# A change to a kernel

A Trainium2 kernel in Tile. Each change is traced through the code before it is run; then its result is given, and at the end why.

## The inputs

From the reference program:

~~~python
D_MODEL = 1024
BATCH = 1
SEQ = 128
DEPTH = 1
DEC_BATCH = 1
DEC_SEQ = 512
PAST_LEN = 256
GRID_W = 64
HEAD_DIM = 64
MIX_A = D_MODEL // 2
MIX_B = D_MODEL // 4
MIX_C = D_MODEL - MIX_A - MIX_B
N_HEADS_A = MIX_A // (2 * HEAD_DIM)
KEY_DIM_B = HEAD_DIM
VAL_DIM_B = HEAD_DIM
N_HEADS_B = MIX_B // VAL_DIM_B
N_HEADS_C = MIX_C // HEAD_DIM
N_KV_C = N_HEADS_C // 2
GQA_GROUP = N_HEADS_C // N_KV_C
D_FF = 4 * D_MODEL
Q_BLOCK = 128
CHUNK = 64
ROPE_THETA = 10000.0
ROPE_AXIS_PAIRS = HEAD_DIM // 4
ALPHA = (2 * DEPTH) ** 0.25
BETA = (8 * DEPTH) ** -0.25
LN_EPS = 1e-6
RMS_EPS = 1e-6
F_MIN = 1e-6
PROJ_SIZES = (MIX_A, MIX_A, MIX_A,
              N_HEADS_B * KEY_DIM_B, N_HEADS_B * KEY_DIM_B,
              N_HEADS_B * KEY_DIM_B,
              N_HEADS_B * VAL_DIM_B, N_HEADS_B * VAL_DIM_B,
              MIX_C, N_KV_C * HEAD_DIM, N_KV_C * HEAD_DIM)
N_IN = sum(PROJ_SIZES)
kernel_name = 'hybrid_diffusion_diffattn_hgrn2_gqa_step'
~~~

The reference program's inputs, by name, type and shape:

~~~text
x_prompt: float32 [1, 128, 1024]
x_sample: float32 [1, 512, 1024]
cache_a_k: float32 [1, 1, 256, 4, 2, 64]
cache_a_v: float32 [1, 1, 256, 4, 128]
cache_c_k: float32 [1, 1, 256, 2, 64]
cache_c_v: float32 [1, 1, 256, 2, 64]
state_b_fwd: float32 [1, 1, 4, 64, 64]
state_b_bwd: float32 [1, 1, 4, 64, 64]
c: float32 [1, 1024]
c_ctx: float32 [1024]
w_ada: float32 [1, 1024, 6144]
b_ada: float32 [1, 6144]
w_in: float32 [1, 1024, 3328]
w_out: float32 [1, 1024, 1024]
lam_q1: float32 [1, 64]
lam_k1: float32 [1, 64]
lam_q2: float32 [1, 64]
lam_k2: float32 [1, 64]
subln_g: float32 [1, 128]
lb_logits_fwd: float32 [1, 256]
lb_logits_bwd: float32 [1, 256]
gnorm_g: float32 [1, 64]
qnorm_g: float32 [1, 64]
knorm_g: float32 [1, 64]
ln1_g: float32 [1, 1024]
ln1_b: float32 [1, 1024]
ln2_g: float32 [1, 1024]
ln2_b: float32 [1, 1024]
w_ff1: float32 [1, 1024, 4096]
w_ff2: float32 [1, 4096, 1024]
~~~

## The kernel

This version passes the check below. Parts that the changes do not touch are left out, as marked.

~~~python
import itertools
import math
from contextlib import ExitStack
import numpy as np
import concourse.bass as bass
import concourse.tile as tile
from concourse import mybir
from concourse._compat import with_exitstack
F32 = mybir.dt.float32
F32R = mybir.dt.float32r
U8 = mybir.dt.uint8
AF = mybir.ActivationFunctionType
ALU = mybir.AluOpType
AX = mybir.AxisListType
PSUM = bass.MemoryType.PSUM
P = 128
# ... lines 17 to 28 left out
NF = DFF // P
HALF = NTOK // 2
# ... lines 31 to 53 left out
def hybrid_layer_kernel(ctx: ExitStack, tc: tile.TileContext, T):
    nc = tc.nc
    V, A, G, PE = nc.vector, nc.scalar, nc.gpsimd, nc.tensor
# ... lines 57 to 72 left out
    def split(hi, lo, src):
        A.copy(hi, src)
        V.tensor_tensor(lo, src, f32(hi), op=ALU.subtract)
    def wslots(name, src, cols, kper, row0=0, nslot=None, swap=False, pool=wp):
# ... lines 77 to 79 left out
        for s in range(nslot):
            raw = pool.tile([P, kper * n], F32, tag="wr", name=f"{name}_r{s}", bufs=NWR)
# ... lines 82 to 139 left out
    with ExitStack() as sctx:
# ... lines 141 to 191 left out
        def first_gemm(j, cols):
            for i in cols:
                h, l = (w[:, i * P : (i + 1) * P] for w in w01[j])
                for st, mv, first, last in ((h, xh, True, False), (h, xl, False, False), (l, xh, False, True)):
                    PE.matmul(acc[i][:, 0:384], st, mv[:, j, 0:384], start=first and j == 0, stop=last and j == NK - 1)
                    PE.matmul(acc[3 + i // 2][:, i % 2 * 256 : i % 2 * 256 + 256], st, mv[:, j, 384:NTOK],
                              start=first and j == 0 and i != 1, stop=last and j == NK - 1 and i > 0,
# ... lines 199 to 289 left out
    def lam_():
# ... lines 291 to 297 left out
        V.tensor_tensor(lam[:, 2:3], lam[:, 0:1], lam[:, 1:2], op=ALU.subtract)
# ... lines 299 to 311 left out
    V.tensor_tensor(lbt[:, 0, :], colc[:, 17:21], colc[:, 17:21], op=ALU.subtract)
# ... lines 313 to 315 left out
    V.tensor_tensor(lbt[:, 3, :], lbt[:, 2, :], lbt[:, 2, :], op=ALU.subtract)
# ... lines 317 to 354 left out
        V.tensor_tensor(q, q, t, op=ALU.mult)
# ... lines 356 to 378 left out
    def b_scores(h):
# ... lines 380 to 399 left out
        V.tensor_tensor(qhat, qhat, q, op=ALU.mult)
        khts = []
        for p0, npair in GROUPS:
# ... lines 403 to 431 left out
            for L in LEVELS:
# ... lines 433 to 435 left out
                V.tensor_tensor(d3, b3, b3[:, :, L : L + 1].to_broadcast([P, n // (2 * L), 2 * L]), op=ALU.subtract)
# ... lines 437 to 447 left out
            V.tensor_tensor(d3, b3, b3[:, :, 4:5].to_broadcast([P, n // 8, 8]), op=ALU.subtract)
# ... lines 449 to 518 left out
        V.tensor_tensor(sq, sq, g1, op=ALU.mult)
        V.tensor_tensor(o1, o1, sq, op=ALU.mult)
# ... lines 521 to 534 left out
        V.tensor_tensor(dst, dst, tmp, op=ALU.add)
# ... lines 536 to 561 left out
    def keys(g):
        tags = (("a_kd0", "a_kd1"), ("a_vh", "a_vl"))[g.par]
        g.k = [p1t(tags[m], [P, NKEY], F32R, name=f"k{m}{g.name}") for m in range(2)]
        for lo, n, srcs in ((0, NLAT, [z[:, g.kcol : g.kcol + P] for z in g.z[1:]]),
# ... lines 566 to 569 left out
            for m in range(2):
                r, o = slice(m * HD, (m + 1) * HD), slice((1 - m) * HD, (2 - m) * HD)
                A.copy(g.k[m][r, lo : lo + n], pk[r, 0:n])
                V.tensor_tensor(g.k[m][o, lo : lo + n], pk[r, 0:n], f32(g.k[m][r, lo : lo + n]), op=ALU.subtract)
    def queries(g, pairs):
        if not hasattr(g, "q"):
            g.q = {}
        for j, (col, ms) in enumerate(pairs):
# ... lines 578 to 580 left out
            for hf, (tag, m) in enumerate(ms):
# ... lines 582 to 588 left out
                V.scalar_tensor_tensor(ql[r], src, QSCALE, f32(qd[r]), op0=ALU.mult, op1=ALU.subtract)
# ... lines 590 to 599 left out
    def softmax_map(g, tag, t, sm, col, name):
        qd, ql, m = g.q[tag]
        ps = ps_s(f"pss{name}")
        qs = slice((t - 1) * P, t * P)
        for lo, n in ((0, 512), (512, 256)):
            PE.matmul(ps[:, lo : lo + n], qd[:, qs], g.k[m][:, lo : lo + n], start=True, stop=False)
            PE.matmul(ps[:, lo : lo + n], ql[:, qs], g.k[m][:, lo : lo + n], start=False, stop=True)
# ... lines 607 to 675 left out
        V.tensor_tensor(sm, sm, cvec, op=ALU.mult)
# ... lines 677 to 853 left out
        V.scalar_tensor_tensor(g, f32(g), lows, r, op0=ALU.mult, op1=ALU.add)
# ... lines 855 to 1002 left out
    V.tensor_tensor(b2, b2, sh2, op=ALU.add)
    right.close()
    out = ExitStack()
    wop = out.enter_context(tc.tile_pool(name="wop", bufs=1, side="right", reuse_waits="tile"))
    wo_raw = wop.tile([P, 2, 1024], F32, tag="wr", name="wo_raw")
    for i in (3, 0, 1, 2, 4):
        wop.tile([P, 2, 1024], F32R, tag=f"w{i}", name=f"wo_{i}")
    mparts, mpool = {}, {}
    for i, (lo, n) in enumerate(((384, 256), (0, 384))):
        mp = out.enter_context(tc.tile_pool(name=f"mxp{i}", bufs=1, side="right", reuse_waits="tile"))
        mpool[lo] = mp
        mparts[lo] = [mp.tile([P, NK, n], F32R, tag=f"mx{p}", name=f"mx{p}{lo}") for p in "hl"]
    for lo, n in ((0, 384), (384, 256)):
        for k in range(NK):
            split(mparts[lo][0][:, k], mparts[lo][1][:, k], mixed[:, blk[k], lo : lo + n])
    def mcols(k, t):
        h, l = mparts[0 if t < 3 else 384]
        c = t % 3 * P
        return (h[:, k, c : c + P], l[:, k, c : c + P])
    big.close()
    xnp = ctx.enter_context(tc.tile_pool(name="xnp", bufs=1, reuse_waits="tile"))
    xn = xnp.tile([P, NT, D], F32, tag="xn", name="xn")
    for t in range(NT):
        nc.gpsimd.dma_start(xn[:, t, :], T["x_prompt"] if t == 0 else T["x_sample"][(t - 1) * P : t * P, :])
    rowp = ctx.enter_context(tc.tile_pool(name="rowp", bufs=1, reuse_waits="tile"))
    stp = ctx.enter_context(tc.tile_pool(name="stp", bufs=1, reuse_waits="tile"))
    dram = ctx.enter_context(tc.tile_pool(name="hdram", bufs=1, space=bass.MemoryType.DRAM))
    stens = ctx.enter_context(ExitStack())
    sps = stens.enter_context(tc.tile_pool(name="stens", bufs=1, reuse_waits="tile"))
    psums = ctx.enter_context(ExitStack())
    fps = [psums.enter_context(tc.tile_pool(name="outps", bufs=8, space=PSUM, reuse_waits="tile"))]
    def ps_f(name):
        return fps[0].tile([P, 512], F32, tag="f", name=name)
    sums = {}
    def parts(*names):
        for n in names:
            t = sps.tile([P, 2, 4, HALF], F32R, tag=n, name=n)
            sums[n] = [t[:, 0], t[:, 1]]
    rawp = stens.enter_context(tc.tile_pool(name="quads", bufs=1, reuse_waits="tile"))
    raws = {(i, j): rawp.tile([P, 4, HALF], F32, tag=f"q{i}{j}", name=f"q{i}{j}") for j in range(2) for i in range(2)}
    def gate_rows(name, n, pss=None):
        out = []
        for v in range(2):
            row = rowp.tile([P, 512], F32, tag=f"row{v}", name=f"{name}{n}{v}")
            pm = pss[v] if pss else ps_f(f"psab{name}{n}{v}")
            PE.matmul(pm, sel[:, v * P : (v + 1) * P], grows[:, n * 512 : (n + 1) * 512], start=True, stop=True)
            A.copy(row, pm)
            out.append(row)
        return out
    def small(tag, shape, name, bufs=2):
        return rowp.tile(shape, F32, tag=tag, name=name, bufs=bufs)
    def residual(t, n, ps, grow, alpha):
        sl = slice(n * 512, (n + 1) * 512)
        g = grow[1 if t == 0 else 0]
        tmp = small("t2k", [P, 512], f"rt{alpha}{t}{n}", 3)
        V.tensor_tensor(tmp, ps, g, op=ALU.mult)
        if alpha is None:
            V.tensor_tensor(xn[:, t, sl], xn[:, t, sl], tmp, op=ALU.add)
        else:
            V.scalar_tensor_tensor(xn[:, t, sl], xn[:, t, sl], alpha, tmp, op0=ALU.mult, op1=ALU.add)
    stats = {}
    def half_stats(t, n, tagn):
        if n == 0:
            stats[t] = rowp.tile([P, 2, 6], F32, tag=f"bs{t}", name=f"bs{tagn}{t}")
        V.bn_stats(stats[t][:, n, :], xn[:, t, n * 512 : (n + 1) * 512])
    def mean_rstd(t, tagn):
        mv = small("mv", [P, 3], f"mv{tagn}{t}")
        V.bn_aggr(mv[:, 0:2], stats[t])
        A.activation(mv[:, 1:2], mv[:, 1:2], AF.Ln, bias=eps)
        A.activation(mv[:, 1:2], mv[:, 1:2], AF.Exp, scale=-0.5)
        V.tensor_scalar(mv[:, 2:3], mv[:, 0:1], -1.0, None, op0=ALU.mult)
        return mv[:, 2:3], mv[:, 1:2]
    def norm_stats(t):
        mv = small("mv", [P, 3], f"mva{t}")
        V.bn_aggr(mv[:, 0:2], stats[t])
        V.tensor_scalar(mv[:, 2:3], mv[:, 0:1], -1.0, None, op0=ALU.mult)
        return mv
    def normalize(t, mv):
        A.activation(mv[:, 1:2], mv[:, 1:2], AF.Ln, bias=eps)
        A.activation(mv[:, 1:2], mv[:, 1:2], AF.Exp, scale=-0.5)
# ... lines 1083 to 1090 stand in the diff
                PE.transpose(pst[t, q][:, k * P : (k + 1) * P], xn[:, t, kk * P : (kk + 1) * P], ident)
    def h2(t, q, *which):
        v = 1 if t == 0 else 0
        spans = ((0, 64, 0, 256), (64, 64, 1, 0)) if t == 2 else ((0, P, t // 3, t * P - t // 3 * HALF),)
        for o, n, th, c0 in (spans[i] for i in which or range(len(spans))):
# ... lines 1096 to 1102 stand in the diff
    def sum_hi(n, src, lo=0, hi=HALF):
        A.copy(sums[n][0][:, :, lo:hi], src[:, :, lo:hi])
    def sum_lo(n, src, lo=0, hi=HALF):
        V.tensor_tensor(sums[n][1][:, :, lo:hi], src[:, :, lo:hi], f32(sums[n][0][:, :, lo:hi]), op=ALU.subtract)
    NU = NF // 2
    U = {}
    class Unit:
        pass
    def load(u, pool, tag):
        g = U[u] = Unit()
        g.w = {}
        g.r = pool.tile([P, 2, 4, 2, P], F32, tag=tag, name=f"wf_r{u}")
        for i in range(2):
            nc.sync.dma_start(
                g.r[:, i].rearrange("p k c n -> p k (c n)"),
# ... lines 1118 to 1129 stand in the diff
        names, off = {1: (("b11",), 0), 2: (("b21", "b22"), 2), 3: (("t1", "t3", "t2", "t4"), 0)}[what]
        src = g.t if what == 3 else g.r[:, 0:1, :, 0, :] if what == 1 else g.r[:, 1].rearrange("p k c n -> p c k n")
        lo, hi = lo or 0, hi or len(names)
        if what == 3:
            h, l = f3[o][0][:, lo:hi], f3[o][1][:, lo:hi]
        elif what == 1 and u == 0:
            h, l = first_b11[:, 0:1], first_b11[:, 1:2]
        else:
            n = len(names)
            h, l = f12[o][:, off + lo : off + hi], f12[o][:, off + n + lo : off + n + hi]
        for i in range(lo, hi):
            g.w[names[i]] = (h[:, i - lo], l[:, i - lo])
        return h, l, src[:, lo:hi]
    def hi_(*a):
        h, l, src = part(*a)
        A.copy(h, src)
    def lo_(*a):
        h, l, src = part(*a)
        V.tensor_tensor(l, src, f32(h), op=ALU.subtract)
    def wo_weights(n):
        out = []
        for s in range(4):
            i = n * 4 + s
            w = wop.tile([P, 2, 1024], F32R, tag=f"w{i % NWS}", name=f"wo{n}_{s}")
            raw = wo_raw[:, i % 2]
            nc.sync.dma_start(raw.rearrange("p (k n) -> p k n", n=512),
                              T["w_out"][s * 256 : (s + 1) * 256, n * 512 : (n + 1) * 512].rearrange("(k p) n -> p k n", p=P))
            split(w[:, 0], w[:, 1], raw)
            out += [(w[:, 0, k * 512 : (k + 1) * 512], w[:, 1, k * 512 : (k + 1) * 512]) for k in range(2)]
        return out
    def wo_gemm(t, n, wk, bank="f"):
        ps = fps[0].tile([P, 512], F32, tag=bank, name=f"pswo{n}{t}")
        for k in range(NK):
            mm3(ps, mcols(k, t), wk[k], k == 0, k == NK - 1)
        return ps
    first_b11 = rawp.tile([P, 2, 4, P], F32R, tag="q10", name="b11_0")
    g1r = gate_rows("g1", 0)
    wk = wo_weights(0)
    for t in range(NT):
        ps = wo_gemm(t, 0, wk)
        residual(t, 0, ps, g1r, ALPHA)
        half_stats(t, 0, "a")
        if t == 0:
            load(0, sps, "s1")
            load(1, sps, "a22")
        if t == 2:
            b_sums(0, sps, "s2")
        if t == 3:
            b_sums(1, stp, "st")
            hi_(0, 1)
            lo_(0, 1)
    raws[1, 0] = rawp.tile([P, 4, HALF], F32, tag="q10", name="q10")
    region = ctx.enter_context(ExitStack())
    region.enter_context(tc.manual_schedule(engines={mybir.EngineType.PE, mybir.EngineType.Activation, mybir.EngineType.DVE, mybir.EngineType.SP}))
    wk = wo_weights(1)
    parts("a11", "a12")
    mvs = {}
    for t in range(NT):
        ps = wo_gemm(t, 1, wk, "y" if t == 4 else "f")
# ... lines 1189 to 1195 stand in the diff
        if 0 < t < 4:
            turn(t - 1)
# ... lines 1198 to 1215 stand in the diff
            sum_hi("a11", raws[0, 0], 0, 256)
            lo_(0, 2)
            normalize(2, mvs[2])
            sum_lo("a11", raws[0, 0], 0, 256)
            sum_hi("a12", raws[0, 1], 0, 256)
            sum_lo("a12", raws[0, 1], 0, 256)
        elif t == 3:
            h2(2, 0, 0)
            h2(2, 1, 0)
            sum_hi("a11", raws[0, 0], 256)
            normalize(3, mvs[3])
            sum_lo("a11", raws[0, 0], 256)
            sum_hi("a12", raws[0, 1], 256)
# ... lines 1229 to 1234 stand in the diff
        out = []
        for q in range(2):
            r = get(f"{nm}{q}")
            nc.gpsimd.dma_start(r, T[nm][:, q * 512 : (q + 1) * 512].to_broadcast([P, 512]))
            out.append(r)
        return out
    hid = {}
    def banks(u):
        U[u].ps = {b: fps[0].tile([P, 512], F32, tag=b, name=f"ps{b}{u}") for b in "xy"}
    def prod(u, b, sn, wn, start):
        ps = U[u].ps[b][:, 0:HALF]
        sh, sl = sums[sn]
        wh, wl = U[u].w[wn]
        for k in range(4):
            for i, (a_, b_) in enumerate(((wh, sh), (wh, sl), (wl, sh))):
                PE.matmul(ps, a_[:, k, :], b_[:, k, :], start=start and k == 0 and i == 0, stop=k == 3 and i == 2,
                          skip_group_check=True)
    def keep(u, i):
        t = kept[:, (3 * u + i - 1) % 6, :]
        A.copy(t, U[u].ps["x"][:, 0:HALF])
        setattr(U[u], f"s{i}", t)
    def relu2(v, src, on_act):
        if on_act:
            A.activation(v, src, AF.Relu)
            A.activation(v, v, AF.Square)
        else:
            V.scalar_tensor_tensor(v, src, 0.0, src, op0=ALU.max, op1=ALU.mult)
    def out_sum(u, b, s, j, th, on_act):
        g = U[u]
        v = st[:, u % 2, j, th * HALF : (th + 1) * HALF]
        V.tensor_tensor(v, g.ps[b][:, 0:HALF], s, op=ALU.add)
        relu2(v, v, on_act)
    def m1(u):
        prod(u, "x", "a11", "b11", True)
    def m2(u):
        prod(u, "y", "a12", "b21", True)
    def m6(u):
        prod(u, "x", "s2", "t2", False)
    def m5(u):
        U[u].ps["z"] = fps[0].tile([P, 512], F32, tag="z", name=f"psz{u}")
        prod(u, "z", "s1", "t1", True)
    def m7(u):
        prod(u, "x", "s3", "t3", False)
    def m4(u):
        prod(u, "x", "a22", "t4", False)
    def m3(u):
        prod(u, "z", "s4", "b22", False)
    def c11(u):
# ... lines 1283 to 1291 stand in the diff
    parked = {}
    def store(u, j):
        i = 2 * u + j
        t = st[:, u % 2, j, :]
        if i < NF - 4:
            parked[i] = dram.tile([P, NTOK], F32, tag=f"hd{i}", name=f"hd{i}")
            nc.gpsimd.dma_start(parked[i], t)
        else:
            hid[i] = t
    def gate2(i, tag):
        r = wop.tile([P, 2, 4, 256], F32, tag=tag, name=f"wad2{i}")
        c0 = 5 * D + i * 256
        for h in range(2):
            nc.sync.dma_start(r[:, h], T["w_ada"][h * 512 : (h + 1) * 512, c0 : c0 + 256].rearrange("(k p) n -> p k n", p=P))
        return lambda: gate_part(c0, None, small("t2k", [P, 512], f"adar2{i}", 3)[:, 0:256], i,
                                 [r[:, h, k] for h in range(2) for k in range(4)],
                                 fps[0].tile([P, 512], F32, tag="f", name=f"psadag2{i}"))
    s1r, s2r, s3r = (wop.tile([P, 4, HALF], F32, tag=f"w{i}", name=f"s{i + 1}r") for i in range(3))
    def sums12(lo, hi):
        c = slice(lo, hi)
        V.tensor_tensor(s1r[:, :, c], raws[1, 0][:, :, c], raws[1, 1][:, :, c], op=ALU.add)
        V.tensor_tensor(s2r[:, :, c], s1r[:, :, c], raws[0, 0][:, :, c], op=ALU.subtract)
# ... lines 1314 to 1340 stand in the diff
    sum_lo("s2", s2r, 192)
    parts("s1")
    sum_hi("s1", s1r)
# ... lines 1344 to 1349 stand in the diff
    keep(0, 2)
    m5(0)
    V.tensor_tensor(s3r, raws[0, 0], raws[1, 0], op=ALU.subtract)
    sums["s3"] = [rawp.tile([P, 4, HALF], F32R, tag=f"q{i}0", name=f"s3{i}") for i in range(2)]
    sum_hi("s3", s3r)
    lo_(1, 3, 0, 2)
    lo_(1, 2, 1, 2)
    m6(1)
    keep(1, 2)
    m5(1)
    sum_lo("s3", s3r)
    lo_(1, 3, 3, 4)
    m7(0)
    parts("a22")
    sum_hi("a22", raws[1, 1])
    sum_lo("a22", raws[1, 1])
    hi_(2, 1)
    hi_(2, 2, 0, 1)
    keep(0, 3)
    m7(1)
# ... lines 1370 to 1377 stand in the diff
    m4(0)
    m4(1)
# ... lines 1380 to 1401 stand in the diff
        split(gh, gl, rows_)
        wall.extend([p[:, i] for p in w] for i in range(2))
        hall.extend((gh[:, i], gl[:, i]) for i in range(2))
    def ff2_raw(dst, i, n):
        nc.sync.dma_start(dst, T["w_ff2"][i * P : (i + 2) * P, n * 512 : (n + 1) * 512].rearrange("(k p) n -> p k n", p=P))
    def rows2(ap):
        return ap[:, 0 : 2 * NTOK].rearrange("p (i n) -> p i n", n=NTOK)
    wall, hall = [], []
    for u in range(2, NU):
        more = u + 1 < NU
        gate = None
        banks(u)
        if u + 2 < NU:
            load(u + 2, wop, f"w{u % 2}")
        elif more:
            raw0 = wop.tile([P, 2, 512], F32, tag="w0", name="wg0_r")
            ff2_raw(raw0, NF - 4, 0)
        m1(u)
        keep(u, 1)
        if u > 2:
            c22(u - 1)
        if more:
            b_sums(u + 1, wop, "w2")
            hi_(u + 1, 1)
        else:
            early = sps.tile([P, 1024 + 2 * NTOK], F32, tag="a11", name="early")
            raw1 = early[:, 0:1024].rearrange("p (k n) -> p k n", n=512)
            ff2_raw(raw1, 0, 0)
            for i in range(2):
                nc.sync.dma_start(early[:, 1024 + i * NTOK : 1024 + (i + 1) * NTOK], parked[i])
        if u > 2:
            m4(u - 1)
            c21(u - 1)
            m3(u - 1)
        if more:
            lo_(u + 1, 1)
            hi_(u + 1, 2)
            if u > 2:
                c12(u - 1)
            lo_(u + 1, 2)
            hi_(u + 1, 3)
        else:
            c12(u - 1)
            f = f12[0].rearrange("p a k n -> p a (k n)")
            pair((f[:, 0:2], f[:, 2:4]), *(rows2(f3[0][i].rearrange("p a k n -> p (a k n)")) for i in range(2)), raw0, st[:, 0])
        m2(u)
        c11(u)
        m6(u)
        keep(u, 2)
        if more:
            lo_(u + 1, 3)
            if 8 <= u < 12:
                gate = gate2(u - 8, f"w{(u + 1) % 2}")
        else:
            w1 = wop.tile([P, 4, 512], F32R, tag="w1", name="wg0_p")
            gs = [wop.tile([P, 2, NTOK], F32R, tag=f"w{i}", name=f"g0_{i}") for i in (2, 0)]
            pair((w1[:, 0:2], w1[:, 2:4]), *gs, raw1, rows2(early[:, 1024:]))
        m5(u)
        m7(u)
        keep(u, 3)
        if gate:
            gate()
    acc = [fps[0].tile([P, 512], F32, tag=b, name=f"psy0{t}") for t, b in enumerate("ffxyz")]
    def pair_gemm(t, m):
        for i in (m, m + 1):
            mm3(acc[t], [p[:, t * P : (t + 1) * P] for p in hall[i]], wall[i], i == 0, False)
    c22(NU - 1)
    pair_gemm(0, 0)
    m4(NU - 1)
    c21(NU - 1)
    pair_gemm(1, 0)
    m3(NU - 1)
    c12(NU - 1)
    for t in range(2, NT):
        pair_gemm(t, 0)
    for t in range(NT):
        pair_gemm(t, 2)
    out.close()
    stens.close()
    hp = ctx.enter_context(tc.tile_pool(name="hidp", bufs=1, reuse_waits="tile"))
    ep = ctx.enter_context(tc.tile_pool(name="ep", bufs=1, side="right", reuse_waits="tile"))
    for tag in ("wh1", "wl1", "wr1", "wr0", "wh0", "wl0", "gh0", "gl0", "gh1", "gl1", "gh2", "gl2", "gh3", "gl3",
                "wh2", "wl2", "gh4", "gl4", "gh5", "gl5", "wh3", "wl3", "gh6", "gl6", "gh7", "gl7", "wh4", "wl4"):
        ep.tile([P, NTOK] if tag[0] == "g" else [P, 2, 512], F32 if tag[1] == "r" else F32R, tag=tag, name=f"{tag}_")
    order = [NF - 4, NF - 3] + list(range(NF - 4)) + [NF - 2, NF - 1]
    for i in range(NF - 8):
        hid[i] = hp.tile([P, NTOK], F32, tag=f"hid{i}", name=f"hidb{i}")
    l1 = [[hp.tile([P, NTOK], F32, tag=f"hid{NF - 8 + 2 * i + q}", name=f"{nm}{q}")[:, 0:512] for q in range(2)]
          for i, nm in enumerate(("ln1_g", "ln1_b"))]
    def alpha_rows(s):
        if s == 0:
            for i, nm in enumerate(("ln1_g", "ln1_b")):
                for q in range(2):
                    nc.gpsimd.dma_start(l1[i][q], T[nm][:, q * 512 : (q + 1) * 512].to_broadcast([P, 512]))
        elif s == 4:
            for i in range(2):
                for q in range(2):
                    A.mul(l1[i][q], l1[i][q], ALPHA)
        elif 4 < s < 5 + 2 * NT:
            t, q = divmod(s - 5, 2)
            sl = slice(q * 512, (q + 1) * 512)
            V.tensor_tensor(xn[:, t, sl], xn[:, t, sl], l1[0][q], op=ALU.mult)
            V.tensor_tensor(xn[:, t, sl], xn[:, t, sl], l1[1][q], op=ALU.add)
        elif s == 5 + 2 * NT:
            for i in range(NF - 8, NF - 4):
                hid[i] = hp.tile([P, NTOK], F32, tag=f"hid{i}", name=f"hidb{i}")
    ws, gs = itertools.count(), itertools.count()
    for n in range(2):
        last = NF - 8
        if n:
            psums.close()
            fps[0] = ctx.enter_context(tc.tile_pool(name="endps", bufs=8, space=PSUM, reuse_waits="tile"))
            acc = [ps_f(f"psy{n}{t}") for t in range(NT)]
            wall, hall = [], []
        for m, i in enumerate(order):
            if n == 0 and m < 4:
                continue
            if i % 2 == 0:
                w = next(ws)
                raw = ep.tile([P, 2, 512], F32, tag=f"wr{w % NWR}", name=f"wg{n}_{i}r")
                nc.sync.dma_start(raw, T["w_ff2"][i * P : (i + 2) * P, n * 512 : (n + 1) * 512].rearrange("(k p) n -> p k n", p=P))
                wk = [ep.tile([P, 2, 512], F32R, tag=f"w{p}{w % NWS}", name=f"wg{n}_{i}{p}") for p in "hl"]
                split(*wk, raw)
            if n == 0 and i in parked:
                nc.sync.dma_start(hid[i], parked[i])
# ... lines 1527 to 1532 stand in the diff
            hall.append((hh, hl))
            if m < last:
                for t in range(NT):
                    ts_ = slice(t * P, (t + 1) * P)
                    mm3(acc[t], (hh[:, ts_], hl[:, ts_]), wall[m], m == 0, False)
        if n == 0:
# ... lines 1539 to 1545 stand in the diff
        for t in range(NT):
            ts_ = slice(t * P, (t + 1) * P)
            for m in range(last, NF):
                mm3(acc[t], (hall[m][0][:, ts_], hall[m][1][:, ts_]), wall[m], False, m == NF - 1)
            residual(t, n, acc[t], g2r, None)
            half_stats(t, n, "b")
            if n == 1:
                nmu, rstd = mean_rstd(t, "b")
                for q in range(2):
                    sl = slice(q * 512, (q + 1) * 512)
                    V.scalar_tensor_tensor(xn[:, t, sl], xn[:, t, sl], nmu, l2[0][q], op0=ALU.add, op1=ALU.mult)
                for q in range(2):
                    sl = slice(q * 512, (q + 1) * 512)
                    V.scalar_tensor_tensor(xn[:, t, sl], xn[:, t, sl], rstd, l2[1][q], op0=ALU.mult, op1=ALU.add)
                    dst = T["y_prompt"] if t == 0 else T["y_sample"][(t - 1) * P : t * P, :]
                    nc.sync.dma_start(dst[:, sl], xn[:, t, sl])
_SHAPES = {
    "x_prompt": (128, 1024), "x_sample": (512, 1024),
    "cache_a_k": (256, 512), "cache_a_v": (256, 512), "cache_c_k": (256, 128), "cache_c_v": (256, 128),
    "state_b_fwd": (4, 64, 64), "state_b_bwd": (4, 64, 64), "c": (8, 128), "c_ctx": (8, 128),
    "w_ada": (1024, 6144), "b_ada": (1, 6144), "w_in": (1024, 3328), "w_out": (1024, 1024),
    "lam_q1": (1, 64), "lam_k1": (1, 64), "lam_q2": (1, 64), "lam_k2": (1, 64), "subln_g": (1, 128),
    "lb_logits_fwd": (4, 64), "lb_logits_bwd": (4, 64), "gnorm_g": (1, 64), "qnorm_g": (1, 64),
    "knorm_g": (1, 64), "ln1_g": (1, 1024), "ln1_b": (1, 1024), "ln2_g": (1, 1024), "ln2_b": (1, 1024),
    "w_ff1": (1024, 4096), "w_ff2": (4096, 1024),
}
_OUTS = [
    ("y_prompt", (128, 1024), (1, 128, 1024)), ("y_sample", (512, 1024), (1, 512, 1024)),
    ("new_a_k", (128, 512), (1, 1, 128, 4, 2, 64)), ("new_a_v", (128, 512), (1, 1, 128, 4, 128)),
    ("new_c_k", (128, 128), (1, 1, 128, 2, 64)), ("new_c_v", (128, 128), (1, 1, 128, 2, 64)),
    ("new_state_fwd", (4, 64, 64), (1, 1, 4, 64, 64)), ("new_state_bwd", (4, 64, 64), (1, 1, 4, 64, 64)),
]
def _constants():
    f = np.float32
    grid = 64
    row = np.repeat(np.arange(NLAT // grid, dtype=f), grid)
    col = (np.arange(NLAT) % grid).astype(f)
    inv = (f(10000.0) ** (-np.arange(16, dtype=f) / f(16))).astype(f)
    ang = np.concatenate([row[:, None] * inv, col[:, None] * inv], axis=-1).astype(f)
    c, s = np.cos(ang).astype(f), np.sin(ang).astype(f)
    cd = np.repeat(c, 2, axis=1)
    sd = np.stack([-s, s], axis=-1).reshape(NLAT, HD)
    def lay(a):
        return np.ascontiguousarray(a.reshape(4, P, HD).transpose(1, 0, 2).reshape(P, 4 * HD))
    i = np.arange(CH)
    si, ti = i[:, None], i[None, :]
    m = [si // 16 == ti // 16, (si // 8 == ti // 8) & (si < ti), (si // 8 == ti // 8) & (si > ti), si == ti]
    masks = np.tile(np.stack(m, axis=1).astype(f).reshape(CH, 4 * CH), (2, 1))
    scanm = np.ones((P, NTOK), f)
    scanm[:, ::CH] = 0.0
    return {"k_ident": np.eye(P, dtype=f), "k_rope_c": lay(cd), "k_rope_s": lay(sd), "k_masks": masks,
            "k_scanm": scanm}
def kernel(**inputs):
    import concourse.bacc as _bacc
    from concourse.bass_utils import run_bass_kernel_spmd as _run
    nc = _bacc.Bacc("TRN2", target_bir_lowering=False, num_devices=1)
    arrays, aps = {}, {}
    def add(name, a):
        a = np.ascontiguousarray(a)
        arrays[f"in_{name}"] = a
        aps[name] = nc.dram_tensor(f"in_{name}", a.shape, mybir.dt.from_np(a.dtype), kind="ExternalInput").ap()
    for name, shape in _SHAPES.items():
        add(name, np.asarray(inputs[name]).reshape(shape))
    add("b_ada8", np.asarray(inputs["b_ada"]).reshape(48, 128))
    add("ln1_g8", np.asarray(inputs["ln1_g"]).reshape(8, 128))
    add("ln1_b8", np.asarray(inputs["ln1_b"]).reshape(8, 128))
    for name, a in _constants().items():
        add(name, a)
    for name, shape, _ in _OUTS:
        aps[name] = nc.dram_tensor(f"out_{name}", shape, F32, kind="ExternalOutput").ap()
    with tile.TileContext(nc) as tc:
        hybrid_layer_kernel(tc, aps)
    r = _run(nc, [arrays], core_ids=[0])
    return tuple(r.results[0][f"out_{name}"].reshape(full) for name, _, full in _OUTS)
~~~

## The check

Each version is built for the chip and then run in the instruction-level simulator with its race detector on. The run must end, and the outputs must be finite and agree with the reference within bounds. A version can fail by a data race, a semaphore race, a deadlock, NaN or inf, wrong values, a read of memory that it has not written, or a refusal by the build. The simulator fills memory that was never written with NaN and refuses most reads of bytes that still belong to an earlier tile. Tile gives a tile its slot at its first write; tiles of one tag take their slots in the order in which the code first writes them, while other ready work may be reordered; a deadlock over slots is found when the kernel is built. The race detector takes semaphore waits and drains, with what follows from them, as order. Queue order serves between TensorE's matmuls and transposes, except in the row-tile case below; on another engine it does not order a compute instruction's write after an earlier compute instruction's read, whatever the distance. It also counts as data races, when nothing orders them, two engines on one PSUM bank and 32-partition quadrant, reads included; two matmuls from different row tiles of one tiling mode into one bank and quadrant; and two Pool instructions in which different Q7 cores both read or both write the same 16 partitions, the cores being counted from each operand's start partition. A wait on an engine's compute instruction covers its earlier compute instructions. Most reads of SBUF or PSUM bytes last written under another tensor's name are refused, padding included.

## Change 1, to the kernel above

~~~diff
--- before.py
+++ after.py
@@ -1083,8 +1083,8 @@
         A.mul(mv[:, 2:3], mv[:, 2:3], mv[:, 1:2])
         A.activation(xn[:, t, :], xn[:, t, :], AF.Identity, scale=mv[:, 1:2], bias=mv[:, 2:3])
     pst = {}
-    def turn(t, bank="f"):
-        for q in range(2):
+    def turn(t, bank="f", qs=(0, 1)):
+        for q in qs:
             pst[t, q] = fps[0].tile([P, 512], F32, tag=bank, name=f"psh{t}{q}")
             for k in range(4):
                 kk = q * 4 + k
@@ -1096,7 +1096,7 @@
             for k in range(4):
                 kk = q * 4 + k
                 dst, src = raws[th, q][:, k, c0 : c0 + n], pst[t, q][:, k * P + o : k * P + o + n]
-                if q:
+                if q and t:
                     V.tensor_scalar(dst, src, a2[:, kk, v : v + 1], b2[:, kk, v : v + 1], op0=ALU.mult, op1=ALU.add)
                 else:
                     A.activation(dst, src, AF.Identity, scale=a2[:, kk, v : v + 1], bias=b2[:, kk, v : v + 1])
@@ -1118,12 +1118,17 @@
                 T["w_ff1"][i * 512 : (i + 1) * 512, u * 256 : (u + 1) * 256].rearrange("(k p) n -> p k n", p=P),
             )
     def b_sums(u, pool, tag):
+        b_sums3(u, pool, tag)
+        b_sum4(u)
+    def b_sums3(u, pool, tag):
         g = U[u]
         r = g.r
         g.t = t = pool.tile([P, 4, 4, P], F32, tag=tag, name=f"wf_t{u}")
         V.tensor_tensor(t[:, 0:2], r[:, :, :, 1, :], r[:, 0].rearrange("p k c n -> p c k n"), op=ALU.subtract)
         V.tensor_tensor(t[:, 2], r[:, 1, :, 1, :], t[:, 0], op=ALU.subtract)
-        V.tensor_tensor(t[:, 3], r[:, 1, :, 0, :], t[:, 2], op=ALU.subtract)
+    def b_sum4(u):
+        g = U[u]
+        V.tensor_tensor(g.t[:, 3], g.r[:, 1, :, 0, :], g.t[:, 2], op=ALU.subtract)
     f12, f3 = [None] * 2, [None] * 2
     def part(u, what, lo=None, hi=None):
         g, o = U[u], u % 2
@@ -1189,7 +1194,7 @@
         if t == 3:
             psums.close()
             fps[0] = psums.enter_context(tc.tile_pool(name="ffps", bufs=2, space=PSUM, reuse_waits="tile"))
-            for b in "xzyf":
+            for b in "xzfy":
                 fps[0].tile([P, 512], F32, tag=b, name=f"ps_{b}")
         if t == 0:
             g1r = gate_rows("g1", 1)
@@ -1198,18 +1203,18 @@
         if t == 2:
             f12 = [mpool[0].tile([P, 6, 4, P], F32R, tag=f"mx{p}", name=f"wf12{p}") for p in "hl"]
             hi_(0, 2)
-            lo_(0, 3)
         residual(t, 1, ps, g1r, ALPHA)
         half_stats(t, 1, "a")
         mvs[t] = norm_stats(t)
         if t == 0:
             normalize(0, mvs[0])
+            f3[0] = [wop.tile([P, 4, 4, P], F32R, tag=tag, name=f"wf3{p}0") for p, tag in (("h", "wr"), ("l", "w3"))]
+            hi_(0, 3)
         elif t == 1:
             h2(0, 0)
             h2(0, 1)
             normalize(1, mvs[1])
-            f3[0] = [wop.tile([P, 4, 4, P], F32R, tag=tag, name=f"wf3{p}0") for p, tag in (("h", "wr"), ("l", "w3"))]
-            hi_(0, 3)
+            lo_(0, 3)
         elif t == 2:
             h2(1, 0)
             h2(1, 1)
@@ -1229,6 +1234,7 @@
             sum_lo("a12", raws[0, 1], 256)
             hi_(1, 1)
             hi_(1, 2, 0, 1)
+            h2(2, 1, 1)
     f3[1] = [mpool[384].tile([P, 4, 4, P], F32R, tag=f"mx{p}", name=f"wf3{p}1") for p in "hl"]
     kept = wop.tile([P, 6, HALF], F32, tag="w4", name="kept")
     def l_rows(nm, get):
@@ -1283,9 +1289,10 @@
         out_sum(u, "y", U[u].s1, 0, 0, False)
     def c22(u):
         out_sum(u, "z", U[u].s3, 1, 1, False)
-    def c21(u):
+    def c21(u, last=True):
         relu2(st[:, u % 2, 0, HALF:NTOK], U[u].ps["x"][:, 0:HALF], True)
-        store(u, 0)
+        if last:
+            store(u, 0)
     def c12(u):
         out_sum(u, "z", U[u].s2, 1, 0, True)
         store(u, 1)
@@ -1314,27 +1321,26 @@
     banks(0)
     banks(1)
     m1(0)
-    keep(0, 1)
+    turn(3, qs=(1,))
+    m2(0)
     h2(2, 0, 1)
+    turn(3, qs=(0,))
     lo_(1, 1)
-    h2(2, 1, 1)
-    m2(0)
-    turn(3)
-    normalize(4, mvs[4])
-    m1(1)
-    turn(4, "z")
     h2(3, 1)
     lo_(1, 2, 0, 1)
+    normalize(4, mvs[4])
+    turn(4, "z")
+    h2(3, 0)
+    h2(4, 0)
+    h2(4, 1)
+    m1(1)
     m2(1)
-    h2(3, 0)
+    keep(0, 1)
     keep(1, 1)
     sums12(0, 192)
-    h2(4, 0)
-    h2(4, 1)
-    hi_(1, 3, 2, 3)
     parts("s2")
     sum_hi("s2", s2r, 0, 192)
-    hi_(1, 3, 0, 2)
+    hi_(1, 3, 2, 3)
     sums12(192, HALF)
     sum_lo("s2", s2r, 0, 192)
     sum_hi("s2", s2r, 192)
@@ -1344,6 +1350,7 @@
     sum_lo("s1", s1r)
     load(2, wop, "w0")
     lo_(1, 3, 2, 3)
+    hi_(1, 3, 0, 2)
     hi_(1, 3, 3, 4)
     hi_(1, 2, 1, 2)
     m6(0)
@@ -1370,8 +1377,8 @@
     V.tensor_tensor(s2r, raws[0, 1], s2r, op=ALU.subtract)
     sums["s4"] = [rawp.tile([P, 4, HALF], F32R, tag=f"q{i}1", name=f"s4{i}") for i in range(2)]
     st = stp.tile([P, 2, 2, NTOK], F32, tag="st", name="st")
+    sum_hi("s4", s2r)
     c11(0)
-    sum_hi("s4", s2r)
     sum_lo("s4", s2r)
     load(3, wop, "w1")
     keep(1, 3)
@@ -1380,22 +1387,24 @@
     c21(0)
     c22(0)
     m3(0)
-    c11(1)
+    c21(1, False)
     c22(1)
-    c21(1)
     lo_(2, 1)
     m3(1)
+    b_sums3(2, wop, "w2")
+    hi_(2, 3, 2, 3)
+    lo_(2, 3, 2, 3)
     lo_(2, 2, 0, 1)
     c12(0)
-    b_sums(2, wop, "w2")
-    hi_(2, 3, 2, 3)
-    lo_(2, 3, 2, 3)
     hi_(2, 3, 0, 2)
+    c11(1)
+    store(1, 0)
     lo_(2, 3, 0, 2)
+    b_sum4(2)
     hi_(2, 3, 3, 4)
+    c12(1)
     lo_(2, 3, 3, 4)
     hi_(2, 2, 1, 2)
-    c12(1)
     lo_(2, 2, 1, 2)
     def pair(w, gh, gl, raw, rows_):
         split(w[0], w[1], raw)
@@ -1527,6 +1536,8 @@
             g = next(gs)
             hh, hl = (ep.tile([P, NTOK], F32R, tag=f"g{p}{g % 8}", name=f"g{p}{n}{i}") for p in "hl")
             split(hh, hl, hid[i])
+            if n == 0 and m == 20:
+                g2r = gate_rows("g2", 0, [fps[0].tile([P, 512], F32, tag=b, name=f"psabg2{b}") for b in "xy"])
             if n == 0 and m >= 8:
                 alpha_rows(m - 8)
             wall.append([p[:, i % 2] for p in wk])
@@ -1539,7 +1550,8 @@
             for i in range(2):
                 nc.sync.dma_start(hid[i], parked[i])
             region.close()
-        g2r = gate_rows("g2", n, [fps[0].tile([P, 512], F32, tag=b, name=f"psabg2{b}") for b in "xy"] if n == 0 else None)
+        else:
+            g2r = gate_rows("g2", n)
         if n == 1:
             l2 = [l_rows(nm, lambda name, i=i: hp.tile([P, NTOK], F32, tag=f"hid{2 * i + int(name[-1])}", name=name)[:, 0:512])
                   for i, nm in enumerate(("ln2_g", "ln2_b"))]
~~~

### Trace

1. Hunks in order.
- `turn` takes `qs`; it allocates `pst[t, q]` only for the listed halves.
- `h2` sends t=0, q=1 to ACT instead of DVE (PSUM `pst[0,1]` to `raws[0,1]`).
- `b_sums` is split into `b_sums3` (`g.t[:, 0:3]`) and `b_sum4` (`g.t[:, 3]`).
- PSUM tag order of "ffps" becomes x, z, f, y, 2 banks each.
- `f3[0]` and `hi_(0, 3)` move to t=0 and `lo_(0, 3)` to t=1 (wop tags "wr", "w3").
- `h2(2, 1, 1)` moves into t=3 (`raws[1,1]`, columns 0:64).
- `c21` gets `last`; `store` becomes optional.
- The block after `banks(1)` is reordered: `turn(3)` in two halves, `keep(0,1)` late, `m2(0)` early.
- `hi_(1,3,0,2)` moves later; `sum_hi("s4")` goes before `c11(0)`.
- The tail of units 0 to 2 is reordered, with `c11(1)` and `store(1,0)` late.
- `gate_rows("g2", 0)` moves to m=20 of the n=0 loop (tags x, y, row0, row1).

2. `turn` and `h2`. The default `qs=(0, 1)` keeps other callers the same. For t=0, `if q and t` is false, so `A.activation(dst, src, AF.Identity, scale=..., bias=...)` runs with [P,1] SBUF operands, the form q=0 already has. ScalarE may read PSUM and write SBUF. Both forms compute a·x+b. Closed.

3. Bank order. `wo_gemm(3, 1)` takes its bank from the closed pool's 8 banks before `psums.close()`, and `residual(3, ...)` reads it later. Could `turn(2)` in the new "f" banks be stuck behind a reader that needs `turn(2)`? Counting old tiles in order: gate rows 0,1; first GEMMs 2 to 6; then ps 7, gate 0,1, ps 2, `pst[0,*]` 3,4, ps 5, `pst[1,*]` 6,7, ps 0. If slots rotate, f is now banks 4,5, last held by `pst[0,1]` and ps(2), whose readers are at t=1 and t=2. Tag y is on 6,7, held by `pst[1,*]`, read at t=2. Even if an overlap fell on ps(3), `residual(3)` needs only `wo_gemm(3)`. No cycle for any slot choice.

4. `f3[0]` at t=0. Who still uses "wr" and "w3"? "wr" is `wo_raw`, [P,2,1024], 2048 floats; `f3` is 4·4·128 = 2048. Its last readers are the splits in `wo_weights(1)`, before the loop. NWS is left out, but the tags declared are w0 to w4, so `i % NWS` with 5 gives w4, w0, w1, w2 for i=4..7. A value of 4 would put i=7 in w3, read by `wo_gemm(4, 1)`; the old version's `lo_(0, 3)` at t=2 would then block DVE ahead of `residual(2)`, which feeds the transposes PE must run before `wo_gemm(4)`. That version passes, so w3 is `wo0_3`, read only in the first loop. The source `U[0].t` comes from `b_sums(0, sps, "s2")` in the first loop. `hi_` at t=0 writes before `lo_` at t=1 reads. Closed.

5. `h2(2, 1, 1)` at t=3. The span is (64, 64, 1, 0), so q=1 on DVE writes `raws[1,1][:, k, 0:64]` from `pst[2,1]`, written by `turn(2)` earlier in the same trip. Does it disturb `first_b11`? That is tag "q10", while `raws[1,1]` is "q11". The q=0 twin, `h2(2, 0, 1)`, is the first write of the new q10 tile and still follows `m1(0)`, the reader of `first_b11`. This closes by the tags.

6. The f slots at `turn(3, qs=(1,))`. There are two slots, held by `pst[2,0]` and `pst[2,1]`. `pst[2,1]` has had its last read at t=3; `pst[2,0]` is still to be read by `h2(2, 0, 1)`, two calls further on. A free-slot choice gives the second at once. If slots rotate instead, PE waits for ACT's `h2(2, 0, 1)`, which needs `turn(2)` and, through q10, `m1(0)`; both precede on PE. ACT has nothing queued ahead of it that needs `m2(0)`, since `keep(0, 1)` moved later. `turn(3, qs=(0,))` follows `h2(2, 0, 1)`. No cycle either way.

7. The queues through that block.
- PE: m1(0), turn3 q1, m2(0), turn3 q0, turn4, m1(1), m2(1).
- ACT: h2(2,0,1), normalize(4), h2(3,0), h2(4,0), keep(0,1), keep(1,1).
- DVE: lo_(1,1), h2(3,1), lo_(1,2,0,1), h2(4,1), sums12.

`turn(4, "z")` needs `normalize(4)`, written before it; that needs `norm_stats(4)` from the loop. m1(1) needs `hi_(1,1)` from t=3 and `lo_(1,1)`; m2(1) needs `lo_(1,2,0,1)`. All point backwards.

Columns: `h2(3)` writes 64:192 and `h2(4)` writes 192:320 of `raws[1,*]`; with 0:64 from t=2 all 320 exist before the sums.

8. Does late `keep(0, 1)` lose a partial? The x bank of unit 0 holds m1 until `m6(0)` adds to it; `keep(0, 1)` still precedes `m6(0)`. m1(1) opens with `start` in the other x slot, and the Trainium skill's PSUM page limits the clear of the bits to the bank of the output. `U[0].s1` is set before `c11(0)`. y slots: the t=4 GEMM, psy0, psy1; psy1 needs `residual(4)`, already issued. z: `pst[4,0]` and `pst[4,1]` are read by `h2(4,*)` before m5(0). Closed.

9. Unit 1 pieces. Index order is t1, t3, t2, t4. `hi_(1,3,2,3)` precedes `lo_(1,3,2,3)`; `hi_(1,3,0,2)` now precedes `m6(0)`, and `lo_(1,3,0,2)` comes after `m5(0)`. m6(1) uses t2 and m5(1) uses t1, both ready. "st" is taken from `wf_t1` at `c11(0)`, after all hi/lo readers of `U[1].t`. `sum_hi("s4")` only reads the finished `s2r` and writes q01/q11, whose earlier readers precede. Closed.

10. Tail. `c21(1, False)` writes `st[:, 1, 0, HALF:]`; `c11(1)` writes `st[:, 1, 0, 0:HALF]`; then `store(1, 0)` sends both halves, i=2 < 28. `c22(1)` reads z before `m3(1)` adds to it; `c12(1)` reads after and stores row 1 with both halves done. Nothing between overwrites psy1.

11. `b_sums3(2, wop, "w2")` takes `s3r`'s slot; its readers `sum_hi/lo("s3")` are earlier. `hi_/lo_(2,3,2,3)` and `(2,3,0,2)` read only `t[:, 0:3]`. Is `t[:, 3]` read unwritten? `b_sum4(2)` stands before `hi_(2, 3, 3, 4)`. The overwritten `f3[0]` belonged to unit 0, whose m4, m5, m6 and m7 are done. `g.r` on w0 lives until the loop's `load(4)`. Closed.

12. `gate_rows("g2", 0, ...)` at m=20. m runs 4 to 31, so `g2r` is made once, before the residuals. x and y have two slots: one each for `acc[2]` and `acc[3]`, the other freed by `c21(15)` and `c11(15)`. Distinct banks, so its `start` leaves the open sums alone. row0 last served `residual(4, 1, ...)`, row1 `residual(0, 1, ...)`. `grows` comes from `gate2` at u=8..11; the body of `gate_part` is left out, but its calls end long before. n=1 takes the `else` with `ps_f`, as before.

13. No step found a fault. The riskiest access is `pst[3,1]` taking an f slot while `pst[2,0]` is unread; `h2(2, 1, 1)` in t=3 has freed a slot, and a wait would close too. The forecast is a pass, with the remaining doubt in left-out lines and in the build's slot handling.

Verdict before the run: it passes the check (chance of passing: 91 in 100).

### Result

The version passed the check. It also gave the right result on a Trainium2 chip.

## Why change 1 passed

A near version read memory that it had not written, or went out of bounds:

~~~text
RuntimeError: Attempt to read data for sbuf tensor st_5822 (id: 684) accessed memory that's potentially conflicting with
  - wf_t1_5278 (line 1126, id: 644)
~~~

From that version to this one:

~~~diff
--- before.py
+++ after.py
@@ -1290,7 +1290,8 @@
     def c22(u):
         out_sum(u, "z", U[u].s3, 1, 1, False)
-    def c21(u):
+    def c21(u, last=True):
         relu2(st[:, u % 2, 0, HALF:NTOK], U[u].ps["x"][:, 0:HALF], True)
-        store(u, 0)
+        if last:
+            store(u, 0)
     def c12(u):
         out_sum(u, "z", U[u].s2, 1, 0, True)
@@ -1387,5 +1388,5 @@
     c22(0)
     m3(0)
-    c21(1)
+    c21(1, False)
     c22(1)
     lo_(2, 1)
@@ -1398,4 +1399,5 @@
     hi_(2, 3, 0, 2)
     c11(1)
+    store(1, 0)
     lo_(2, 3, 0, 2)
     b_sum4(2)
~~~

The easiest place to break was `store`, which sends the whole row `st[:, u % 2, j, :]`: two halves by two writers. For unit 1, row 0, `c21` writes `HALF:NTOK` and `c11` writes `0:HALF`. The change moves `c11(1)` far behind `c21`, so `c21(1, False)` skips its store and `store(1, 0)` stands directly after `c11(1)`.

The near version still called `c21(1)`, whose `store(u, 0)` read the row before `c11(1)`. `st` shares tag "st" with unit 1's `wf_t1`, made by `b_sums(1, stp, "st")`. The unwritten half is floats 1280 to 1599 of each partition, inside the 2048 of `wf_t1`, hence the message naming `st_5822` over `wf_t1_5278`. It names no instruction, so the store as reader is likely, but the two versions differ only in this.

The kernel before the change wrote `c11(1)` ahead of `c21(1)`. Unit 0 still has `c11(0)` before `c21(0)`, and in the loop `c11(u)` precedes the next trip's `c21(u - 1)`. The deciding rule is the check's: most reads of SBUF or PSUM bytes last written under another tensor's name are refused. The chip also gave the right result.

The trace in hindsight. Step 10 decided it: it lists both half writers of the row and puts `store(1, 0)` after them.

Step 6 gives a wrong reason in "since `keep(0, 1)` moved later": `keep(0, 1)` copies the x bank, so it needs `m1(0)` and never `m2(0)`; the conclusion of the step stands without it.

Step 9 is false in "writes q01/q11": `sum_hi` writes only `sums["s4"][0]`, which is q01; q11 is written by `sum_lo`, which the change leaves after `c11(0)`.

Step 13 ranked `pst[3,1]` as riskiest; the only failing run shown concerned the row store. Step 4 inferred `NWS` from the earlier pass, and step 12 rested on the left-out body of `gate_part`. The pass shows that the new bank order, the early `f3[0]` and the `g2` rows at m=20 build and run cleanly, without printing those values.

To carry over. When a change moves one of several writers of a buffer past a helper that also stores the whole buffer, list every writer of the stored range and check that each is issued before the store, especially where the slot last held another tile.
